# A change to a kernel

A Trainium2 kernel in Tile. Each change is traced through the code before it is run; then its result is given, and at the end why.

## The inputs

From the reference program:

~~~python
D_MODEL = 1024
BATCH = 1
SEQ = 256
DEPTH = 2
HEAD_DIM = 64
N_NSA_HEADS = 8
N_NSA_KV = 2
NSA_GROUP = N_NSA_HEADS // N_NSA_KV
N_FOX_HEADS = 8
MIX_WIDTH = (N_NSA_HEADS + N_FOX_HEADS) * HEAD_DIM
N_BRANCH = 3
CMP_LEN = 32
CMP_STRIDE = 16
CMP_HIDDEN = 256
SEL_BLOCK = 64
SEL_TOPK = 16
WINDOW = 512
Q_BLOCK = 128
SEL_Q_BLOCK = 32
ROPE_THETA = 500000.0
ROPE_DIMS = HEAD_DIM // 4
D_FF = 4 * D_MODEL
NORM_EPS = 1e-6
NEG_INF = -1e30
FORCED_SCORE = 1e4
NSA_Q_COLS = N_NSA_HEADS * HEAD_DIM
KV_COLS = N_NSA_KV * HEAD_DIM
NSA_GATE_COLS = N_NSA_HEADS * N_BRANCH
FOX_COLS = N_FOX_HEADS * HEAD_DIM
FOX_F_COLS = N_FOX_HEADS
COL_SIZES = (NSA_Q_COLS, KV_COLS, KV_COLS, KV_COLS, KV_COLS, KV_COLS, KV_COLS, NSA_GATE_COLS, FOX_COLS, FOX_COLS, FOX_COLS, FOX_F_COLS)
IN_COLS = NSA_Q_COLS + 6 * KV_COLS + NSA_GATE_COLS + 3 * FOX_COLS + FOX_F_COLS
kernel_name = "nsa_fox_hymba_sandwich_trunk"
_drawn_inputs = setup_inputs
def setup_inputs(seed: int = 0) -> dict:
    key = jax.random.key(seed)
    ks = jax.random.split(key, 22)
    f32 = jnp.float32
    nrm = lambda k, shape, fan_in: jax.random.normal(k, shape, f32) * (fan_in ** -0.5)
    small = lambda k, shape, sc: sc * jax.random.normal(k, shape, f32)
    gain = lambda k: 1.0 + 0.05 * jax.random.normal(k, (DEPTH, D_MODEL), f32)
    cmp_in = CMP_LEN * HEAD_DIM
    return {
        "x": jax.random.normal(ks[0], (BATCH, SEQ, D_MODEL), f32),
        "w_in": nrm(ks[1], (DEPTH, D_MODEL, IN_COLS), D_MODEL),
        "b_nsa_gate": small(ks[2], (DEPTH, NSA_GATE_COLS), 0.01),
        "b_forget": jax.random.uniform(ks[3], (DEPTH, N_FOX_HEADS), f32, minval=1.0, maxval=6.0),
        "cmp_pos_k": small(ks[4], (DEPTH, CMP_LEN, HEAD_DIM), 0.1),
        "cmp_w1_k": nrm(ks[5], (DEPTH, cmp_in, CMP_HIDDEN), cmp_in),
        "cmp_b1_k": small(ks[6], (DEPTH, CMP_HIDDEN), 0.01),
        "cmp_w2_k": nrm(ks[7], (DEPTH, CMP_HIDDEN, HEAD_DIM), CMP_HIDDEN),
        "cmp_b2_k": small(ks[8], (DEPTH, HEAD_DIM), 0.01),
        "cmp_pos_v": small(ks[9], (DEPTH, CMP_LEN, HEAD_DIM), 0.1),
        "cmp_w1_v": nrm(ks[10], (DEPTH, cmp_in, CMP_HIDDEN), cmp_in),
        "cmp_b1_v": small(ks[11], (DEPTH, CMP_HIDDEN), 0.01),
        "cmp_w2_v": nrm(ks[12], (DEPTH, CMP_HIDDEN, HEAD_DIM), CMP_HIDDEN),
        "cmp_b2_v": small(ks[13], (DEPTH, HEAD_DIM), 0.01),
        "w_out": nrm(ks[14], (DEPTH, MIX_WIDTH, D_MODEL), MIX_WIDTH),
        "w_up": nrm(ks[15], (DEPTH, D_MODEL, D_FF), D_MODEL),
        "w_down": nrm(ks[16], (DEPTH, D_FF, D_MODEL), D_FF),
        "g_pre_mix": gain(ks[17]),
        "g_post_mix": gain(ks[18]),
        "g_pre_mlp": gain(ks[19]),
        "g_post_mlp": gain(ks[20]),
    }
def setup_inputs(seed=0):
    import zlib
    import numpy as np
    out = dict(_drawn_inputs(seed))
    spreads = {}
    factors = {'b_nsa_gate': 26.762,
     'cmp_pos_k': 6.475,
     'cmp_b1_k': 64.0,
     'cmp_b2_k': 64.0,
     'cmp_b1_v': 8.0,
     'cmp_b2_v': 5.165}
    for name, (base, spread) in spreads.items():
        noise = np.random.default_rng([zlib.crc32(name.encode()), seed]).standard_normal(out[name].shape)
        drawn = base * np.exp(spread * noise) if base else spread * noise
        out[name] = __import__('jax').numpy.asarray(drawn.astype(out[name].dtype))
    for name, factor in factors.items():
        out[name] = (out[name] * factor).astype(out[name].dtype)
    return out
~~~

## The kernel

This version passes the check below. Parts that the changes do not touch are left out, as marked.

~~~python
import collections
import heapq
from contextlib import ExitStack, contextmanager
import numpy as np
import concourse.bass as bass
import concourse.tile as tile
from concourse import mybir
F32 = mybir.dt.float32
F32R = mybir.dt.float32r
AF = mybir.ActivationFunctionType
OP = mybir.AluOpType
PSUM = bass.MemoryType.PSUM
P = 128
D = 1024
S = 256
NT = 2
DEPTH = 2
HD = 64
FF = 4096
NIN = 2848
NEG = -1e30
LASTK = 4
LANE = 0.9
PASSES = 4
LANDING = 2500.0
SLACK, LATE = {"vector": 20, "scalar": 20}, 2000
RAMP = {0: 250, 1: 420}
WAIT = 0.7
WARM = (256, 256, 256, 256, 128)
ENTER, LEAVE = 90, 200
SEQ = [(2, 0), (2, 1), (2, 2), (2, 3), (3, 0), (3, 1), (3, 2), (3, 3)]
EVKEY = 1
FIRSTS = [(k, k + 1) for k in range(8)]
NFIRST = 768
HOLD = 300
REACH = 40
UPK = 7
TOK, WBUFS, RBUFS = 6, 7, 9
LOAD_LEAD, SPLIT_LEAD = 12, 1
OPERANDS = ("whi", "wlo", "xT", "act0", "act1", "qT", "kx0", "kx1", "raw", "gain", "tok", "rl",
            "pr", "prT", "x0", "x1", "fV", "hs", "cs", "pcT", "vbig", "vS", "vW", "kstk", "kstv", "rT")
EPS = 1e-6
CHUNKS = [(512, 1024), (1024, 1312), (0, 512), (1312, 1824), (1824, 2336), (2336, 2848)]
TURNED = ((0, 3), (1, 3), (0, 4), (1, 4))
SEGS = ((0, 128, 0), (128, 384, 1))
GELU_C = 1.5957691216057308
C_ID, C_ROPE, C_SID, C_TRI, C_MASK, C_CM, C_M01, C_SEL, C_HALF, C_REST, C_END = np.cumsum(
    [0, 128, 64, 32, 256, 256, 32, 32, 8, 2, 2]).tolist()
def constants():
    c = np.zeros((P, C_END), np.float32)
    i = np.arange(P)
    c[:, C_ID:C_ID + P] = np.eye(P)
    causal = np.where(i[None, :] <= i[:, None], 0.0, NEG)
# ... lines 54 to 68 left out
    for j in range(2):
        c[j * HD:j * HD + HD, C_HALF + j] = 1.0
    c[:, C_REST] = i // 32 % 2
    c[:, C_REST + 1] = 1 - i // 32 % 2 * 2
# ... lines 73 to 95 left out
    flat = [n for names in left for n in names]
# ... lines 97 to 100 left out
    def __init__(self, pool, shape, dtype, name, tag, bufs, psum):
        self.pool, self.shape, self.dtype, self.name, self.tag, self.bufs = pool, shape, dtype, name, tag, bufs
        self.psum, self.real = psum, None
        self.size = int(np.prod(shape[1:]))
        self.writes, self.reads, self.ops = [], [], 0
class View:
    def __init__(self, buf, p, ix, dtype, chain=()):
        self.buf, self.p, self.ix, self.dtype, self.chain = buf, p, ix, dtype, chain
    @property
    def shape(self):
        return [self.p[1] - self.p[0]] + list(self.ix.shape)
    def _with(self, step, p=None, ix=None, dtype=None):
        return View(self.buf, p or self.p, self.ix if ix is None else ix, dtype or self.dtype, self.chain + (step,))
    def __getitem__(self, key):
        key = key if isinstance(key, tuple) else (key,)
        a, b, _ = key[0].indices(self.p[1] - self.p[0])
        return self._with(lambda ap: ap[key], (self.p[0] + a, self.p[0] + b), self.ix[key[1:]])
    def rearrange(self, pattern, **sizes):
        return self._with(lambda ap: ap.rearrange(pattern, **sizes), ix=_regroup(self.ix, pattern, sizes))
    def to_broadcast(self, shape):
        return self._with(lambda ap: ap.to_broadcast(shape), ix=np.broadcast_to(self.ix, shape[1:]))
    def bitcast(self, dtype):
        return self._with(lambda ap: ap.bitcast(dtype), dtype=dtype)
    def partition_broadcast(self, n):
        return self._with(lambda ap: ap.partition_broadcast(n))
    def mask(self):
        m = np.zeros(self.buf.size, bool)
        m[self.ix.ravel()] = True
        return m
    def resolve(self):
        ap = self.buf.real
        for step in self.chain:
            ap = step(ap)
        return ap
# ... lines 135 to 137 left out
class Recorder:
    def __init__(self, nc, tc):
        self.nc, self.tc = nc, tc
        self.ops, self.stages, self.fifo, self.key, self.hot, self.lane, self.group = [], [], {}, None, False, None, None
        self.after = None
        for e in ("tensor", "vector", "scalar", "gpsimd", "sync"):
            setattr(self, e, _Engine(self, e))
    def tile(self, pool, shape, dtype, name, tag=None, bufs=1, psum=False):
        tag = tag or name
        b = Buf(pool, shape, dtype, name, (id(pool), tag), bufs, psum)
        b.label = tag
        return View(b, (0, shape[0]), np.arange(b.size).reshape(shape[1:]), dtype)
    @contextmanager
    def stretch(self):
        self.group = []
        yield
        parts, self.group = self.group, None
        self.add("tensor", "stretch", (parts[0][1][0], parts[0][1][1], parts), {})
    def add(self, engine, name, args, kw):
        if self.group is not None:
            assert engine == "tensor"
# ... lines 159 to 161 left out
        op.engine, op.name, op.args, op.kw = engine, name, args, kw
# ... lines 163 to 167 left out
        for _, a, k in args[2] if name == "stretch" else [(name, args, kw)]:
# ... lines 169 to 174 left out
        op.bufs = []
# ... lines 176 to 179 left out
            def against(entries):
                for o, p, q, bank in entries:
                    if o is not op and o not in deps and (
                            (bank and engine == "tensor") or
                            (p[0] < v.p[1] and v.p[0] < p[1] and (m & q).any())):
                        deps[o] = _latency(o, op)
# ... lines 186 to 256 left out
    def schedule(self):
# ... lines 258 to 260 left out
        for op in self.ops:
            op.missing, op.ready, op.start = len(op.deps), 0.0, None
            for b in op.bufs:
                left[b] = b.ops
        waiting = {e: [] for e in ("tensor", "vector", "scalar", "gpsimd", "sync")}
        busy = dict.fromkeys(waiting, 0.0)
        bus, tiled, loads = 0.0, (P, P), 0
# ... lines 268 to 271 left out
        def estimate(op, memo):
            if op not in memo:
                memo[op] = max(op.ready, t, busy[op.engine] if op.urgent else 0)
                if op.missing > 6 or not op.urgent or not fits(op):
                    memo[op] = 1e12
                elif op.missing:
                    memo[op] = max([memo[op]] + [estimate(d, memo) + d.cost + lat for d, lat in op.deps.items()
                                                 if d.start is None])
            return memo[op]
        def fits(op):
            taken = {}
            for b in op.bufs:
                if b not in live:
                    n = taken.get(b.tag, 0)
                    if free[b.tag] <= n or self.fifo[b.tag][head[b.tag] + n] is not b:
                        return False
                    taken[b.tag] = n + 1
            return True
# ... lines 290 to 292 left out
        while events:
# ... lines 294 to 298 left out
            for e, ops in waiting.items():
                while busy[e] <= t:
                    best = None
                    for op in ops:
                        if op.ready <= t and (best is None or (best.urgent, -best.rank) < (op.urgent, -op.rank)) and fits(op):
                            best = op
                    if best is None:
                        break
                    if e == "tensor" and best.small and not small_last and not best.urgent and t < best.ready + HOLD:
                        more = [op for op in ops if op.ready <= t and fits(op)]
                        if sum(op.small for op in more) < 2:
                            best = min((op for op in more if not op.small), key=lambda op: op.rank, default=best)
                    if e == "tensor" and small_last and not best.urgent and not best.small:
                        more = [op for op in ops if op.small and op.ready <= t and op.rank < best.rank + REACH and fits(op)]
                        best = min(more, key=lambda op: op.rank, default=best)
                    if not best.urgent and e != "tensor" and not force:
                        q = hot[e]
                        while q and q[0].start is not None:
                            q.popleft()
                        memo = {}
                        if any(estimate(op, memo) < t + WAIT * best.cost for op in list(q)[:4] if op.start is None and fits(op)):
                            break
                    ops.remove(best)
                    for b in best.bufs:
                        if b not in live:
                            live.add(b)
                            free[b.tag] -= 1
                            head[b.tag] += 1
                    best.start = t
                    out.append(best)
                    if e == "sync":
                        busy[e] = t + 450
                        bus = max(bus, t + 1150) + best.cost + RAMP.get(loads, 0)
                        best.end = bus + 900 + (LATE if loads >= len(FIRSTS) else 0)
                        loads += 1
                    else:
                        busy[e] = best.end = t + best.cost
                        small_last = best.small if e == "tensor" else small_last
                        if e == "tensor" and best.tile != tiled:
                            busy[e] = best.end = best.end + (tiled == (P, P)) * ENTER + (tiled != (P, P)) * LEAVE
                            tiled = best.tile
                    count += 1
                    heapq.heappush(events, (busy[e], count, None))
                    for b in best.bufs:
                        left[b] -= 1
                        if not left[b]:
                            count += 1
                            heapq.heappush(events, (best.end + (260 if b.psum else 150), count, b.tag))
                    for s in best.succs:
                        s.ready = max(s.ready, t, best.end + s.deps[best])
                        s.missing -= 1
                        if not s.missing:
                            waiting[s.engine].append(s)
                            count += 1
                            heapq.heappush(events, (s.ready, count, None))
            force = not events and len(out) < len(self.ops)
            if force:
                heapq.heappush(events, (t + 100, 0, None))
        assert len(out) == len(self.ops), (len(out), len(self.ops))
        return out
    def emit(self):
        with self.tc.manual_schedule():
            for op in self.order():
                for b in op.bufs:
                    b.real = b.real if b.real is not None else b.pool.tile(b.shape, b.dtype, name=b.name, tag=b.label, bufs=b.bufs)
                real = lambda v: v.resolve() if isinstance(v, View) else v
                for name, args, kw in op.args[2] if op.name == "stretch" else [(op.name, op.args, op.kw)]:
                    getattr(getattr(self.nc, op.engine), name)(
                        *[real(v) for v in args], **{k: real(v) for k, v in kw.items()})
class _Engine:
    def __init__(self, rec, engine):
        self.rec, self.engine = rec, engine
    def __getattr__(self, name):
        return lambda *args, **kw: self.rec.add(self.engine, name, args, kw)
def _tile(op):
    up = lambda n: next(m for m in (32, 64, P) if n <= m)
    lhsT = op.args[1]
    return (P, P) if op.name == "transpose" else (up(lhsT.shape[0]), up(int(np.prod(lhsT.shape[1:]))))
def _latency(a, b):
    if a.engine == "sync":
        return 50.0
    if a.engine == b.engine == "tensor":
        return 0.0
    if a.engine == "tensor":
        return 360.0 if b.name == "tensor_tensor_reduce" else 200.0
    if b.engine == "tensor":
        return 260.0 if a.engine == "vector" else 230.0
    return 130.0 if a.engine == "vector" else 145.0
def _product(name, args, side):
    n = int(np.prod(args[0].shape[1:]))
    rounded = args[1].dtype == F32R
    if name == "transpose":
        return 85.0 if rounded else 109.0
    if side > 1:
        return n / 2.4 + 20 if rounded else n / 0.6 + (60 if n >= 256 else 11)
    return max(118.0, n / 2.4 + (14 if n > 256 else 13)) if rounded else max(220.0, n / 0.6 + 7)
def _cost(op, views):
    out = op.args[0] if op.args else op.kw["out"]
    n = int(np.prod(out.shape[1:]))
    part = 100 * (out.shape[0] < P)
    if op.engine == "gpsimd":
        return 200 + 0.72 * n + 10 * int(np.prod(out.shape[1:-1]))
    if op.engine == "sync":
        v = views[0][1]
        return v.shape[0] * int(np.prod(v.shape[1:])) * 4 / 360.0
    if op.engine == "tensor":
        if op.name == "stretch":
            side = P // min(op.tile)
            return sum(_product(*x[:2], side) for x in op.args[2][::side])
        return _product(op.name, op.args, 1)
    if op.engine == "vector":
        if op.name == "reciprocal":
            return 60 + 6.5 * n
        if op.name == "tensor_reduce":
            n = int(np.prod(op.args[1].shape[1:]))
        fast = op.name in ("tensor_copy", "tensor_scalar", "memset") and not any(v.buf.psum for _, v in views)
        aps = sum(isinstance(v, View) for v in op.args[2:4]) if op.name == "tensor_scalar" else int(
            op.name == "scalar_tensor_tensor" and isinstance(op.args[2], View))
        return 68 + part + 64 * aps + n * (0.52 if fast else 1.04) + 10 * (op.name == "tensor_tensor_reduce")
    src = op.args[1]
    aps = sum(isinstance(op.kw.get(k), View) for k in ("bias", "scale", "accum_out"))
    return n / 1.2 + (55 if src.buf.psum else 92) + 93 * aps
class Weights:
    def __init__(self, nc, tile, units):
        self.nc, self.tile, self.units = nc, tile, units
        self.raw, self.marks = {}, []
    def load(self, i):
        kind, shape, src = self.units[i]
        self.raw[i] = self.tile([P] + shape, F32, name="w1" if kind == "raw" else "wraw", tag="raw", bufs=RBUFS)
        self.nc.sync.dma_start(self.raw[i], src)
    def get(self, i):
        nc, marks = self.nc, self.marks
        assert len(marks) == i
        marks.append(len(nc.ops))
        if i not in self.raw:
            nc.key = marks[max(i - LOAD_LEAD, 0)]
            self.load(i)
        kind, shape, src = self.units[i]
        raw = self.raw.pop(i)
        nc.key = None
        if kind == "raw":
            return raw
        nc.key = marks[max(i - SPLIT_LEAD, 0)]
        hi = self.tile([P] + shape, F32R, name="whi", tag="whi", bufs=WBUFS)
        lo = self.tile([P] + shape, F32R, name="wlo", tag="wlo", bufs=WBUFS)
        for j in range(shape[0]) if i < len(FIRSTS) else [slice(None)]:
            if i > 1:
                nc.scalar.activation(hi[:, j], raw[:, j], AF.Copy)
            else:
                nc.vector.tensor_copy(hi[:, j], raw[:, j])
            nc.vector.tensor_sub(lo[:, j], raw[:, j], hi[:, j].bitcast(F32))
        nc.key = None
        return hi, lo
def body(tc, A, consts_in, out):
    with ExitStack() as ctx:
        sb = {False: ctx.enter_context(tc.tile_pool(name="ops", bufs=1))}
        sb[True] = ctx.enter_context(tc.tile_pool(name="sb", bufs=1))
        pp = ctx.enter_context(tc.tile_pool(name="pp", bufs=1, space=PSUM))
        dram = ctx.enter_context(tc.tile_pool(name="dram", bufs=1, space=bass.MemoryType.DRAM))
        tc.nc.scalar.preload_act_table_set("natural_log_exp_and_others")
        rec = Recorder(tc.nc, tc)
        trunk(rec, A, consts_in, out, sb, pp, dram)
        rec.emit()
def trunk(nc, A, consts_in, out, sbp, pp, dram):
    def tile(shape, dtype, name, tag=None, bufs=1):
        return nc.tile(sbp[(tag or name) not in OPERANDS], shape, dtype, name, tag, bufs)
    def psum(tag):
        return nc.tile(pp, [P, 512], F32, tag, tag, {"acc": 2, "x": 2, "s": 3, "o": 1}[tag], psum=True)
    def small(shape, name, bufs=2):
        return tile(shape, F32, name=name, tag=name, bufs=bufs)
    units, index = [], {}
    def add_unit(key, shape, src, kind="split"):
        index[key] = len(units)
        units.append((kind, shape, src))
    PARTS = [(0, 2), (2, 4), (4, 6), (6, 8)]
    FIRST = FIRSTS
    parts_of = lambda l, c: FIRST if (l, c) == (0, 0) else PARTS
    RIDES = {}
# ... lines 477 to 479 left out
    for l in range(DEPTH):
        at = 0
# ... lines 482 to 498 left out
        wd = A["w_down"][l].rearrange("(k p) n -> p k n", p=P)
        def up_units(fc):
            for q in range(4):
                if fc:
                    add_unit((l, "up", fc, q), [8, P], A["w_up"][l, 4 * (fc - 1) + q])
                else:
                    add_unit((l, "up", fc, q), [2, 512], wu0[:, 2 * q:2 * q + 2])
        up_units(0)
        for fc in range(8):
# ... lines 508 to 511 left out
    W = Weights(nc, tile, units)
    def weight(*key):
        return W.get(index[key])
    tokt = lambda name: tile([P, 512], F32, name=name, tag="tok", bufs=TOK)
    X = [tile([P, D], F32, name=f"x{t}") for t in range(NT)]
    cst = tile([P, C_END], F32, name="cst")
    ident = cst[:, C_ID:C_ID + P]
    xin = A["x"][0].rearrange("(t p) d -> t p d", p=P)
    gcol = small([P, 8], "gcol", 1)
    both = tile([P, 2, D], F32, name="first", tag="gain")
# ... lines 522 to 537 left out
    nc.after = nc.ops[-1]
    def load_rest():
        for t in range(NT):
            for n in range(2):
                nc.sync.dma_start(X[t][:, n * 512:n * 512 + 512], xin[t][:, n * 512:n * 512 + 512])
        nc.sync.dma_start(cst[:, :C_TRI], consts_in[:, :C_TRI])
    load_rest()
    nc.after = None
    warm = nc.nc.const_aps.tensor(0.0, [P, S])
    ps = psum("o")
# ... lines 548 to 557 left out
    for t in range(NT):
        nc.vector.memset(lf[t], 0.0)
    def load_gains(*rows):
        g = tile([P, 2, D], F32, name="gains", tag="gain")
        for i, (name, l) in enumerate(rows):
            nc.sync.dma_start(g[:, i, :], A[name][l].partition_broadcast(P))
        return [g[:, i, :] for i in range(2)]
    def load_params(l):
        bias = small([P, 32], "bias")
        nc.sync.dma_start(bias, A["bias"][l].partition_broadcast(P))
        w2t = small([P, 560], "w2", 1)
        nc.sync.dma_start(w2t[:, :550], A["w2"][l])
        w2 = w2t[:, :512].rearrange("p (s c j d) -> p s c j d", s=2, c=2, j=2)
        return w2t[:, 512:550], bias, {"k": w2[:, 0], "v": w2[:, 1]}
    def mm3(ps, a, b, start, stop, check=True):
        for j, (u, v) in enumerate(((0, 0), (0, 1), (1, 0))):
            nc.tensor.matmul(ps, a[u], b[v], start=start and j == 0, stop=stop and j == 2,
                             skip_group_check=not check)
    def split(src, dst):
        nc.scalar.activation(dst[0], src, AF.Copy)
        nc.vector.tensor_sub(dst[1], src, dst[0].bitcast(F32))
    def rsqrt_sum(a, b, eps=EPS, last=False):
        w = small([P, 5], "rsqrt", 6)
        c, d, y, t, r = (w[:, i:i + 1] for i in range(5))
# ... lines 582 to 584 left out
        nc.scalar.activation(y, y, AF.Exp, scale=-0.5)
# ... lines 586 to 592 left out
    def squares_of_x(t, tag):
        ssq = small([P, 2], tag + "s")
        for n in range(2):
            junk = small([P, 512], "rl")
            nc.scalar.activation(junk, X[t][:, half(n)], AF.Square, scale=1.0 / 32.0, accum_out=ssq[:, n:n + 1])
        return ssq[:, 0:1], ssq[:, 1:2]
    def new_xT():
        both = tile([P, 8, 2, S], F32R, name="xT", bufs=1)
        return [both[:, :, j, :] for j in range(2)] + [both]
    half = lambda n: slice(n * 512, n * 512 + 512)
    def to_xT(t, n, xg, xT):
        ps = psum("s")
        with nc.stretch():
            for k in range(4):
                nc.tensor.transpose(ps[:, k * P:k * P + P], xg[:, k * P:k * P + P], ident)
        split(ps.rearrange("p (k n) -> p k n", k=4), [y[:, 4 * n:4 * n + 4, t * P:t * P + P] for y in xT[:2]])
    def pre_gain(g_post, g_next):
        xo = []
        for t in range(NT):
            xo.append(tile([P, D], F32, name="xo", tag="qT", bufs=3))
            nc.vector.tensor_mul(xo[t], X[t], g_next)
        nc.vector.tensor_mul(g_next, g_next, g_post)
        return g_next, xo
    def sandwich(t, acc, g_post, pre=None, xT=None, eps=EPS, store=None):
        sq = small([P, 2], "sq")
        m, mg = [None, None], [None, None]
        def times(name, n, gain):
            y = tokt(name)
            nc.vector.tensor_mul(y, acc[n], gain[:, half(n)])
            return y
# ... lines 623 to 652 left out
    def rope(dst, src, t, nh):
        o = C_ROPE + 32 * t
        cc = cst[:, None, o:o + 16].to_broadcast([P, nh, 16])
        ns = cst[:, None, o + 16:o + 24].to_broadcast([P, nh, 8])
        sn = cst[:, None, o + 24:o + 32].to_broadcast([P, nh, 8])
        t1 = small([P, 8, 16], "rope1", 1)[:, :nh, :]
        t2 = small([P, 8, 16], "rope2", 1)[:, :nh, :]
        nc.vector.tensor_mul(t1[:, :, 0:8], src[:, :, 8:16], ns)
        nc.vector.tensor_mul(t1[:, :, 8:16], src[:, :, 0:8], sn)
        nc.vector.tensor_mul(t2, src[:, :, 0:16], cc)
        nc.vector.tensor_add(dst[:, :, 0:16], t2, t1)
    qT_tile = lambda name: tile([P, 4, S], F32, name=name, tag="qT", bufs=3)
    heads = lambda x: x.rearrange("p (h d) -> p h d", d=HD)
    xT = new_xT()
    def first_xT(k):
        hi, lo = (y[:, k, :] for y in xT[:2])
        g = (gcol if k else gcol0)[:, k:k + 1]
        nc.scalar.activation(hi, xTk[k], AF.Copy, scale=g)
        nc.vector.scalar_tensor_tensor(lo, xTk[k], g, hi.bitcast(F32), op0=OP.mult, op1=OP.subtract)
        if k == 0:
            nc.vector.tensor_copy(gcol, gcol0)
    ident_r = tile([P, P], F32R, name="identr")
    r_mix = [None, None]
    carry = None
    for l in range(DEPTH):
# ... lines 678 to 686 left out
        vS, vW, fV, gate = ([None] * 2 for _ in range(4))
        gates = small([P, NT, 24], "gate")
        T = {}
        oT = {}
        accs = {}
        def dup(dst, src, r):
            nc.scalar.activation(dst.rearrange("p (h j d) -> p h j d", j=2, d=HD),
                                 heads(src)[:, :, None, :].to_broadcast([P, src.shape[1] // HD, 2, HD]),
                                 AF.Copy, scale=r)
        def evac0(t, ps):
            r = r_mix[t]
            kv_tok[t] = tokt("kv_tok")
            dup(kv_tok[t], ps[:, 0:256], r)
            kS[t] = tile([P, 256], F32, name="kS", tag="kSW", bufs=3)
            dup(kS[t], ps[:, 256:384], r)
            vS[t] = small([P, 128], "vS")
            nc.vector.tensor_scalar(vS[t], ps[:, 384:512], r, None, op0=OP.mult)
            rope(heads(kS[t]), heads(kS[t]), t, 4)
# ... lines 705 to 726 left out
        def evac2(t, ps):
            q_tok[t] = tokt("q_tok")
            nc.scalar.activation(q_tok[t], ps, AF.Copy, scale=r_mix[t])
            q_rot[t] = tile([P, 8, 2, HD], F32R, name="q_rot", tag="qT", bufs=3)
            hi, lo = q_rot[t][:, :, 0, :], q_rot[t][:, :, 1, :]
            q = heads(tokt("q"))
            nc.vector.tensor_scalar(q, heads(ps), r_mix[t], None, op0=OP.mult)
            rope(q, heads(q_tok[t]), t, 8)
            nc.scalar.activation(hi, q, AF.Copy)
            nc.vector.tensor_sub(lo, q, hi.bitcast(F32))
        def evac5(t, ps):
            fV[t] = tile([P, 512], F32, name="fV", tag="fV", bufs=2)
            nc.scalar.activation(fV[t], ps, AF.Copy, scale=r_mix[t])
        def transpose_into(dst, src, t, eng):
            ps = psum("s")
            for j in range(4):
                nc.tensor.transpose(ps[:, j * P:j * P + P], src[:, j * P:j * P + P], ident)
            o = dst[:, :, t * P:t * P + P]
            i = ps.rearrange("p (j n) -> p j n", j=4)
            if eng:
                nc.scalar.activation(o, i, AF.Copy)
            else:
                nc.vector.tensor_copy(o, i)
        def k_transpose(br, src):
            ps = psum("s")
            with nc.stretch():
                for g in range(2):
                    for t in range(NT):
                        nc.tensor.transpose(ps[:, g * S + t * P:g * S + t * P + P], src[t][:, g * P:g * P + P], ident)
            split(ps.rearrange("p (g n) -> p g n", g=2), [y[:, :, br, :] for y in kx])
# ... lines 757 to 783 left out
                T["hs" + s] = tile([P, 256], F32, name="hs")
                nc.vector.tensor_copy(T["hs" + s], T["hid"][:, :256])
# ... lines 786 to 789 left out
                nc.tensor.matmul(pT[:, c * 32:c * 32 + 32], T["hs" + s][:, c * P:c * P + P],
                                 cst[:, C_SID:C_SID + 32], start=True, stop=True)
# ... lines 792 to 802 left out
        def hidden_gelu(s):
            u, z = T["gu" + s], T["gz" + s]
            nc.vector.tensor_scalar(z, z, 1.0, None, op0=OP.add)
            nc.vector.reciprocal(z, z)
            h = small([P, 2, 32], "gh")
            nc.vector.tensor_mul(h, u, z)
            T["gh" + s] = h
        def by_half(dst, ps, bias):
            for g in range(2):
                nc.vector.scalar_tensor_tensor(dst[:, g], ps[:, None, 16 * g:16 * g + 16].to_broadcast([P, 2, 16]),
                                               par["smT"][:, bias:bias + 1],
                                               cst[:, C_HALF:C_HALF + 2, None].to_broadcast([P, 2, 16]), op0=OP.add, op1=OP.mult)
        def compressed_k():
            ps = psum("s")
            for c in range(2):
                nc.tensor.matmul(ps[:, 0:32], par["w2"]["k"][:, c].rearrange("p j d -> p (j d)"), T["ghk"][:, c, :],
                                 start=c == 0, stop=c == 1)
            by_half(kbd, ps, 36)
        def compressed_v():
            ps = psum("s")
            for c in range(2):
                nc.tensor.matmul(ps[:, 0:32], par["w2"]["v"][:, c].rearrange("p j d -> p (j d)"), T["ghv"][:, c, :],
                                 start=c == 0, stop=c == 1)
            vt = small([P, 2, 2, 16], "vt", 1)
            by_half(vt, ps, 37)
            x = vt.rearrange("p g j n -> p g (j n)")[:, :, None, :].to_broadcast([P, 2, 2, 32])
            hi, lo = (vrep[:, :, b:b + 2].rearrange("p g a j n -> p g a (j n)") for b in (0, 2))
            nc.scalar.activation(hi, x, AF.Copy)
            nc.vector.tensor_sub(lo, x, hi.bitcast(F32))
        def compressed_vT():
            ps = psum("s")
            for g in range(2):
                nc.tensor.transpose(ps[:, g * P:g * P + P].bitcast(F32R),
                                    vrep[:, g].rearrange("p a j n -> p (a j n)"), ident_r)
            T["vbig"] = tile([P, 2, P], F32R, name="vbig")
            nc.scalar.activation(T["vbig"], ps[:, :S].rearrange("p (g d) -> p g d", g=2), AF.Copy)
        b8 = lambda x: x.to_broadcast([P, NT, 8, 16])
        block_row = lambda o: b8(cst[:, o:o + 32].rearrange("p (t n) -> p t n", t=NT)[:, :, None, :])
        def compressed_scores():
            T["cps"] = ps = psum("s")
            for p in range(4):
                nc.tensor.matmul(ps[32 * p:32 * p + 32, :S], kbd[:, p // 2].rearrange("p j n -> p (j n)"),
                                 T["qT"][:, p, :], start=True, stop=True, tile_position=(0, 32 * p))
# ... lines 846 to 872 left out
        def compressed_T():
            T["pcT"] = []
            for g in range(2):
                ps = psum("s")
                for a in range(2):
                    for t in range(NT):
                        nc.tensor.transpose(ps[:, a * S + t * P:a * S + t * P + P].bitcast(F32R),
                                            T["pcs"][t][:, 2 * g + a].rearrange("p b n -> p (b n)"), ident_r)
                T["pcT"].append(tile([P, 512], F32R, name="pcT", tag="tok", bufs=TOK))
                nc.scalar.activation(T["pcT"][g], ps, AF.Copy)
        def forget_sums():
            ps = psum("s")
            f = [x.rearrange("p a b -> p (a b)") for x in lf]
            nc.tensor.matmul(ps[:, :S], f[0], cst[:, C_TRI:C_TRI + S], start=True, stop=False)
            nc.tensor.matmul(ps[:, P:S], f[1], cst[:, C_TRI:C_TRI + P], start=False, stop=True)
            cum = small([P, S], "cs", 1)
            nc.scalar.activation(cum, ps[:, :S], AF.Copy)
            T["cum"] = nc.tile(dram, [8, 384], F32, name="sums", bufs=2)
            for o, n in ((0, P), (P, S)):
                nc.sync.dma_start(T["cum"][:, o:o + n], cum[0:8, :n])
        def forget_bias(pair):
            b = tile([P, 2, 384], F32, name="bias", tag="raw", bufs=RBUFS)
            nc.sync.dma_start(b, T["cum"][2 * pair:2 * pair + 2, :].partition_broadcast(P))
            for o in (0, 2 * P):
                nc.gpsimd.affine_select(out=b[:, :, o:o + P], in_=b[:, :, o:o + P], pattern=[[0, 2], [-1, P]],
                                        compare_op=OP.is_ge, fill=NEG, base=0, channel_multiplier=1)
            T["fb", pair] = b
        def in_chunk(c, evac, by_token=False):
            n = CHUNKS[c][1] - CHUNKS[c][0]
            parts = parts_of(l, c)
            begin = len(nc.ops)
            ps = [None, None]
            ws = {}
            def piece(t, k, hi, lo, k0):
                if k == 0:
                    ps[t] = psum("o" if by_token and t == 0 else "x" if c in (0, 2) else "acc")
                mm3(ps[t][:, :n], [y[:, k, t * P:t * P + P] for y in xT[:2]], (hi[:, k - k0, :], lo[:, k - k0, :]),
                    k == 0, k == 7)
# ... lines 911 to 987 left out
        def row_scales():
            ps = psum("s")
            for t in range(NT):
                nc.tensor.matmul(ps[:, t * P:t * P + P], r_mix[t].to_broadcast([P, P]), ident, start=t == 0, stop=t == 1,
                                 skip_group_check=True)
            T["r"] = small([P, S], "rT", 1)
            nc.scalar.activation(T["r"], ps[:, :S], AF.Copy)
        def out_k(k, ts=(0, 1), w=None):
            hi, lo = w or weight(l, "out", k)
            kind = "nsa" if k < 4 else "fox"
            for t in ts:
                for n in range(2):
                    if k == 0:
                        accs[t, n] = psum("x" if t == 0 else "acc")
                    mm3(accs[t, n], [oT[kind, j][:, k % 4, t * P:t * P + P] for j in range(2)],
                        (hi[:, 0, half(n)], lo[:, 0, half(n)]), k == 0, k == 7)
                    yield
        done = set()
        def stream():
            def part(name, gen):
                yield from gen
                done.add(name)
# ... lines 1010 to 1014 left out
            for k in range(LASTK):
                while ("o", k) not in done or "nsa" not in done:
                    yield "wait"
                yield from part(("out", k), out_k(k))
        st_gen = stream()
        def step():
            lane, nc.lane = nc.lane, None
            r = next(st_gen, "end")
            nc.lane = lane
            return r
        def fill(n):
            for _ in range(n):
                if step() in ("wait", "end"):
                    return
        def fill_to(name):
            while name not in done:
                assert step() not in ("wait", "end")
        def fox_scores(pair):
            ps = [psum("s") for _ in range(2)]
            rows = [slice(par * HD, par * HD + HD) for par in range(2)]
            with nc.stretch():
                for o, n, q0 in ((0, 128, 0), (128, 256, 128)):
                    for par, h in enumerate(rows):
                        nc.tensor.matmul(ps[par][:, o:o + n], T["fqT"][h, pair, q0:q0 + P], T["fkT"][h, pair, 0:n],
                                         start=o == 0, stop=o > 0, skip_group_check=True)
            return [(x[:, 0:128], x[:, 128:384]) for x in ps]
        def nsa_scores(e):
            pair, par = e[1:3]
            g = pair // 2
            q = T["qS"][:, 2 * pair + par, :]
            ps = [psum("s"), psum("x")]
            for t, n in ((0, P), (1, S)):
                for j in range(2):
                    nc.tensor.matmul(ps[t][:, :2 * n].rearrange("p (b n) -> p b n", b=2), q[:, t * P:t * P + P],
                                     kx[j][:, g, :, 0:n], start=j == 0, stop=j == 1)
            return [(ps[0][:, br * P:br * P + P], ps[1][:, br * S:br * S + S]) for br in range(2)]
        def scores(e):
# ... lines 1052 to 1056 left out
            else:
                if br == 1:
                    T["sc"] = nsa_scores(e)
                ps = T["sc"][br - 1]
            p = small([P, 384], "pr", 3)
            st = small([P, 4], "st", 4)
            for a, b, t in SEGS:
                nc.vector.tensor_tensor_reduce(
                    out=p[:, a:b], in0=ps[t], in1=T["fb", pair][:, par, a:b] if kind == "fox" else
                    cst[:, C_MASK + 256 - (b - a):C_MASK + 256], op0=OP.add, op1=OP.min,
                    scale=-0.125, scalar=3.0e38, accum_out=st[:, t:t + 1])
            for a, b, t in SEGS:
                nc.scalar.activation(p[:, a:b], p[:, a:b], AF.Exp, scale=-1.0, bias=st[:, t:t + 1],
                                     accum_out=st[:, 2 + t:3 + t])
            return p, st
        def scale(e, p, st):
            kind, pair, par, br = e[:4]
            nc.vector.reciprocal(st[:, 2:4], st[:, 2:4])
            for a, b, t in SEGS:
                if kind == "fox":
                    nc.vector.tensor_scalar(p[:, a:b], p[:, a:b], st[:, 2 + t:3 + t], None, op0=OP.mult)
                else:
                    c = 3 * (2 * pair + par) + br
                    nc.vector.tensor_scalar(p[:, a:b], p[:, a:b], st[:, 2 + t:3 + t], gate[t][:, c:c + 1],
                                            op0=OP.mult, op1=OP.mult)
        def probs_T(p, eng, e):
            ps = psum("s")
            with nc.stretch():
                for a in (0, 128, 256):
                    nc.tensor.transpose(ps[:, a:a + P], p[:, a:a + P], ident)
            kind, pair, par, br = e
            if kind == "nsa" and pair % 2:
                if br == 1:
                    T["prX"] = tile([P, 4, S], F32, name="prX", tag=f"act{par}", bufs=2).rearrange("p b n -> p (b n)")
                pT = T["prX"][:, (br - 1) * 384:br * 384]
            else:
                pT = small([P, 384], "prT", 6)
            if eng:
                nc.scalar.activation(pT, ps[:, :384], AF.Copy)
            else:
                nc.vector.tensor_copy(pT, ps[:, :384])
            return pT
        def pv(o, pairs, alone):
            with nc.stretch():
                for q, terms in enumerate(pairs):
                    for i, (pT, V, cols) in enumerate(terms):
                        for kb in range(2):
                            for par in range(2):
                                h = slice(par * HD, par * HD + HD)
                                c = cols[par]
                                if kb == 0:
                                    nc.tensor.matmul(o[h, q * S:q * S + S], V[0][:, c:c + HD], pT[par][:, 0:S],
                                                     start=alone and q == 0 and i == 0, stop=False, skip_group_check=True)
                                else:
                                    nc.tensor.matmul(o[h, q * S + P:q * S + S], V[1][:, c:c + HD], pT[par][:, S:S + P],
                                                     start=False, stop=i == len(terms) - 1,
                                                     skip_group_check=True)
        def o_evac(o, kind, pair):
            if (kind, 0) not in oT:
                for j in range(2):
                    oT[kind, j] = tile([P, 4, S], F32R, name="oT", tag=f"act{j}", bufs=2)
            split(o.rearrange("p (b n) -> p b n", b=2), [oT[kind, j][:, pair - 1:pair + 1, :] for j in range(2)])
            for x in (pair - 1, pair):
                done.add(("o", x + (0 if kind == "nsa" else 4)))
# ... lines 1121 to 1153 left out
        def q_transpose(t, n):
            ps = psum("s")
            for j in range(4):
                nc.tensor.transpose(ps[:, j * P:j * P + P].bitcast(F32R),
                                    q_rot[t][:, 4 * n + j].rearrange("p j d -> p (j d)"), ident_r)
            o = T["qS"][:, 4 * n:4 * n + 4, t * P:t * P + P]
            i = ps.rearrange("p (j n) -> p j n", j=4)
            if n:
                nc.scalar.activation(o, i, AF.Copy)
            else:
                nc.vector.tensor_copy(o, i)
# ... lines 1165 to 1172 left out
        hidden_gelu("k")
        fill(1)
        compressed_k()
        flat = [("nsa", pair, par, br) for pair in range(4) for par in range(2) for br in (1, 2)]
        flat += [("fox", pair, par, 0) for pair in range(4) for par in range(2)]
        side = {0: lambda: fill_to("c3"), 1: compressed_exp, 2: lambda: (compressed_scale(), hidden_T("v")),
                3: lambda: (compressed_T(), hidden_gelu("v")),
                6: compressed_v, 7: compressed_vT, 14: lambda: fill_to("c4"), 17: lambda: fill_to("c5")}
        st = {}
        pTs = {}
        o = None
        nc.lane = len(nc.ops)
        for i in range(len(flat) + 4):
            if 0 <= i - 1 < len(flat):
                scale(flat[i - 1], *st[i - 1])
            if i < len(flat):
                if 14 <= i < 22 and i % 2 == 0:
                    forget_bias(i // 2 - 7)
                st[i] = scores(flat[i])
                if i == 15:
                    done.add("nsa")
                    g_post, g_pre2 = load_gains(("g_post_mix", l), ("g_pre_mlp", l))
            fill(1)
            if i in side:
                side[i]()
                fill(1)
            if 0 <= i - 2 < len(flat):
                pTs[flat[i - 2]] = probs_T(st.pop(i - 2)[0], 1, flat[i - 2])
            fill(1)
            j = i - 3
            if 0 <= j < len(flat) and flat[j][2] == 1 and flat[j][3] != 1:
                kind, pair, par, br = flat[j]
                if pair % 2:
                    o = psum("o")
                    if br:
                        nc.tensor.matmul(o, T["vbig"][:, pair // 2], T["pcT"][pair // 2], start=True, stop=False,
                                         skip_group_check=True)
                    cols = lambda q: [(q // 2) * HD] * 2 if br else [2 * q * HD, 2 * q * HD + HD]
                    pv(o, [[([pTs.pop((kind, q, x, b)) for x in range(2)], (fV, vS, vW)[b], cols(q))
                            for b in ((1, 2) if br else (0,))] for q in (pair - 1, pair)], not br)
                    o_evac(o, kind, pair)
            if i >= 12 or i % 2:
# ... lines 1215 to 1218 left out
        pre = pre_gain(g_post, g_pre2)
        wl = [weight(l, "out", k) for k in range(LASTK, 8)]
        xT = new_xT()
        def out_last(t, n):
            for k in range(LASTK, 8):
                hi, lo = wl[k - LASTK]
                mm3(accs[t, n], [oT["fox", j][:, k % 4, t * P:t * P + P] for j in range(2)],
                    (hi[:, 0, half(n)], lo[:, 0, half(n)]), False, k == 7)
        def urgent(gen):
            nc.hot = True
            next(gen)
            nc.hot = False
        steps = [sandwich(t, [accs[t, 0], accs[t, 1]], g_post, pre, xT) for t in range(NT)]
        out_last(0, 0)
        out_last(0, 1)
# ... lines 1234 to 1237 left out
        urgent(steps[1])
        nc.stages.append(len(nc.ops))
        last_l = l == DEPTH - 1
        g_post2, gpre = load_gains(("g_post_mlp", l), *([] if last_l else [("g_pre_mix", l + 1)]))
        if not last_l:
            params = load_params(l + 1)
        epss = []
        def row_factors():
            for t in range(NT):
                a, b = squares_of_x(t, "rp")
                x = small([P, 2], "epsr", 4)
                nc.vector.scalar_tensor_tensor(x[:, 0:1], a, EPS, b, op0=OP.add, op1=OP.add)
                nc.vector.scalar_tensor_tensor(x[:, 1:2], x[:, 0:1], EPS, x[:, 0:1], op0=OP.mult, op1=OP.mult)
                epss.append(x[:, 1:2])
        def up(fc, then=None):
            a = [tile([P, 4, S], F32R, name="aT", tag=f"act{j}", bufs=2) for j in range(2)]
            for b in (0, 2):
                ws = [weight(l, "up", fc, b + i) for i in range(2)]
                two = [psum("s") for _ in range(2)]
                for ps, (hi, _) in zip(two, ws):
                    for k in range(8):
                        nc.tensor.matmul(ps, hi[:, k, :], xT[2][:, k].rearrange("p j n -> p (j n)"), start=k == 0,
                                         stop=False, skip_group_check=True)
                for ps, (_, lo) in zip(two, ws):
                    for k in range(8):
                        nc.tensor.matmul(ps[:, S:], lo[:, k, :], xT[0][:, k, :], start=False, stop=k == 7,
                                         skip_group_check=True)
                if then is not None and b == 0:
                    then()
                h = tokt("h")
                for i, ps in enumerate(two):
                    d = h[:, i * S:i * S + S]
                    nc.scalar.activation(d, ps[:, S:], AF.Copy)
                    nc.vector.tensor_add(d, ps[:, :S], d)
                rl = small([P, 512], "rl")
                nc.scalar.activation(rl, h, AF.Relu)
                nc.vector.tensor_mul(h, rl, rl)
                d = [y[:, b:b + 2, :].rearrange("p b n -> p (b n)") for y in a]
                nc.scalar.activation(d[0], rl, AF.Square)
                nc.vector.tensor_sub(d[1], h, d[0].bitcast(F32))
            return a
        def up0():
            a = [tile([P, 4, S], F32R, name="aT", tag=f"act{j}", bufs=2) for j in range(2)]
            ws = [None] * 4
            h2 = [None, None]
            def products(t, ps, k0, k1):
                for k in range(k0, k1):
                    if ws[k // 2] is None:
                        ws[k // 2] = weight(l, "up", 0, k // 2)
                    w = ws[k // 2]
                    mm3(ps, [y[:, k, t * P:t * P + P] for y in xT[:2]], [y[:, k % 2, :] for y in w], k == 0, k == 7)
            def square(t, ps):
                rl = small([P, 512], "rl")
                nc.scalar.activation(rl, ps, AF.Relu)
                h2[t] = tokt("h2")
                nc.vector.scalar_tensor_tensor(h2[t], ps, 0.0, rl, op0=OP.max, op1=OP.mult)
            def turn(t):
                ps = psum("s")
                for b in range(4):
                    nc.tensor.transpose(ps[:, b * P:b * P + P], h2[t][:, b * P:b * P + P], ident)
                split(ps.rearrange("p (b n) -> p b n", b=4), [y[:, :, t * P:t * P + P] for y in a])
            ps0 = psum("s")
# ... lines 1300 to 1308 left out
            products(1, ps1, 4, 8)
            square(1, ps1)
            return a, lambda: turn(1)
        ys = {}
        act, then = up0()
        for fc in range(8):
            if fc < 7:
                nxt = up(fc + 1, then)
                then = None
            if fc == 0:
                row_factors()
            def down(t, n, k, w):
                if fc == 0 and k == 0:
                    ys[t, n] = psum("x" if t == 0 else "acc")
                mm3(ys[t, n], [act[j][:, k, t * P:t * P + P] for j in range(2)],
                    (w[0][:, 0, half(n)], w[1][:, 0, half(n)]), fc == 0 and k == 0, fc == 7 and k == 3)
            if fc < 7:
                for k in range(4):
                    w = weight(l, "dn", fc, k)
                    for t in range(NT):
                        for n in range(2):
                            down(t, n, k, w)
                act = nxt
                continue
            pre = None
            if not last_l:
                xT = new_xT()
                pre = pre_gain(g_post2, gpre)
            ws = [None] * 4
            steps = [sandwich(t, [ys[t, 0], ys[t, 1]], g_post2, pre, xT, epss[t],
                              out[0].rearrange("(t p) d -> t p d", p=P)[t] if last_l else None) for t in range(NT)]
            for t in range(NT):
                for n in range(2):
                    for k in range(4):
                        if ws[k] is None:
                            ws[k] = weight(l, "dn", fc, k)
                        down(t, n, k, ws[k])
                    if t == 1 and n == 0 and not last_l:
                        urgent(steps[0])
# ... lines 1348 to 1350 left out
_BIG = ["x", "w_in", "cmp_w1_k", "cmp_w1_v", "w_out", "w_up", "w_down",
# ... lines 1352 to 1367 left out
    rows = np.concatenate([a["cmp_pos_k"].reshape(DEPTH, 16, P), a["cmp_pos_v"].reshape(DEPTH, 16, P),
                           a["cmp_b1_k"].reshape(DEPTH, 2, P), a["cmp_b1_v"].reshape(DEPTH, 2, P),
                           np.concatenate([a["cmp_b2_k"]] * 2 + [a["cmp_b2_v"]] * 2, axis=1).reshape(DEPTH, 2, P)], axis=1)
# ... lines 1371 to 1379 left out
def kernel(**inputs):
# ... lines 1381 to 1384 left out
    for name, a in layouts({k: np.asarray(v) for k, v in inputs.items()}).items():
        arrays[f"in_{name}_dram"] = a
        aps[name] = nc.dram_tensor(f"in_{name}_dram", a.shape, F32, kind="ExternalInput").ap()
    out = nc.dram_tensor("out_0_dram", (1, S, D), F32, kind="ExternalOutput").ap()
# ... lines 1389 to 1393 left out
~~~

## The check

Each version is built for the chip and then run in the instruction-level simulator with its race detector on. The run must end, and the outputs must be finite and agree with the reference within bounds. A version can fail by a data race, a semaphore race, a deadlock, NaN or inf, wrong values, a read of memory that it has not written, or a refusal by the build. The simulator fills memory that was never written with NaN and refuses most reads of bytes that still belong to an earlier tile. Tile gives a tile its slot at its first write; tiles of one tag take their slots in the order in which the code first writes them, while other ready work may be reordered; a deadlock over slots is found when the kernel is built.

## Change 1, to the kernel above

~~~diff
--- before.py
+++ after.py
@@ -405,7 +405,7 @@
         if op.name == "stretch":
             side = P // min(op.tile)
             return sum(_product(*x[:2], side) for x in op.args[2][::side])
-        return _product(op.name, op.args, 1)
+        return _product(op.name, op.args, 1) / (P // op.tile[0])
     if op.engine == "vector":
         if op.name == "reciprocal":
             return 60 + 6.5 * n
@@ -1249,23 +1249,28 @@
                 nc.vector.scalar_tensor_tensor(x[:, 0:1], a, EPS, b, op0=OP.add, op1=OP.add)
                 nc.vector.scalar_tensor_tensor(x[:, 1:2], x[:, 0:1], EPS, x[:, 0:1], op0=OP.mult, op1=OP.mult)
                 epss.append(x[:, 1:2])
+        HALVES = [slice(h * HD, h * HD + HD) for h in range(2)]
+        def rotate():
+            for r in range(4):
+                for h, rows in enumerate(HALVES):
+                    yield r, (r + 2 * h) % 4, rows
         def up(fc, then=None):
             a = [tile([P, 4, S], F32R, name="aT", tag=f"act{j}", bufs=2) for j in range(2)]
+            ws = [weight(l, "up", fc, b) for b in range(4)]
+            four = [psum("s") for _ in range(3)] + [psum("o")]
+            for k in range(8):
+                for r, b, rows in rotate():
+                    nc.tensor.matmul(four[b], ws[b][0][rows, k, :], xT[2][rows, k].rearrange("p j n -> p (j n)"),
+                                     start=k == 0 and r < 2, stop=False, skip_group_check=True)
+            for k in range(8):
+                for r, b, rows in rotate():
+                    nc.tensor.matmul(four[b][:, S:], ws[b][1][rows, k, :], xT[0][rows, k, :], start=False,
+                                     stop=k == 7 and r > 1, skip_group_check=True)
+            if then is not None:
+                then()
             for b in (0, 2):
-                ws = [weight(l, "up", fc, b + i) for i in range(2)]
-                two = [psum("s") for _ in range(2)]
-                for ps, (hi, _) in zip(two, ws):
-                    for k in range(8):
-                        nc.tensor.matmul(ps, hi[:, k, :], xT[2][:, k].rearrange("p j n -> p (j n)"), start=k == 0,
-                                         stop=False, skip_group_check=True)
-                for ps, (_, lo) in zip(two, ws):
-                    for k in range(8):
-                        nc.tensor.matmul(ps[:, S:], lo[:, k, :], xT[0][:, k, :], start=False, stop=k == 7,
-                                         skip_group_check=True)
-                if then is not None and b == 0:
-                    then()
                 h = tokt("h")
-                for i, ps in enumerate(two):
+                for i, ps in enumerate(four[b:b + 2]):
                     d = h[:, i * S:i * S + S]
                     nc.scalar.activation(d, ps[:, S:], AF.Copy)
                     nc.vector.tensor_add(d, ps[:, :S], d)
@@ -1318,16 +1323,21 @@
             if fc == 0:
                 row_factors()
             def down(t, n, k, w):
-                if fc == 0 and k == 0:
-                    ys[t, n] = psum("x" if t == 0 else "acc")
                 mm3(ys[t, n], [act[j][:, k, t * P:t * P + P] for j in range(2)],
-                    (w[0][:, 0, half(n)], w[1][:, 0, half(n)]), fc == 0 and k == 0, fc == 7 and k == 3)
+                    (w[0][:, 0, half(n)], w[1][:, 0, half(n)]), False, fc == 7 and k == 3, check=False)
             if fc < 7:
+                if fc == 0:
+                    for t in range(NT):
+                        for n in range(2):
+                            ys[t, n] = psum("x" if t == 0 else "acc")
                 for k in range(4):
                     w = weight(l, "dn", fc, k)
-                    for t in range(NT):
-                        for n in range(2):
-                            down(t, n, k, w)
+                    for u, v in ((0, 0), (0, 1), (1, 0)):
+                        for r, b, rows in rotate():
+                            t, n = b // 2, b % 2
+                            nc.tensor.matmul(ys[t, n], act[u][rows, k, t * P:t * P + P], w[v][rows, 0, half(n)],
+                                             start=fc == 0 and k == 0 and u + v == 0 and r < 2, stop=False,
+                                             skip_group_check=True)
                 act = nxt
                 continue
             pre = None
~~~

### Trace

1. Hunks in order.
 - `_cost`: a single tensor op's cost is divided by `P // op.tile[0]`. Scheduler estimate only.
 - `up`: `HALVES` and `rotate()` are new. Four weights are taken first. `four` is three "s" banks and one "o" bank. Each K=128 product becomes two K=64 products, on partitions 0-63 and 64-127. `then()` moves behind all products and before the evacuation.
 - `down`: the `ys` banks (two "x", two "acc") are allocated up front at `fc == 0`. For fc 0 to 6 the products are halved in the same way. For fc 7 `mm3` stays, with `start` False and `check=False`.

2. Shapes. `ws[b][0]` is [128, 8, 128], so `[rows, k, :]` is [64, 128]. `xT[2][rows, k]` is [64, 2, 256], flattened to 512 columns, which is one 2 KiB bank. In `down`, `act[u][rows, k, t*P:...]` is [64, 128] and `w[v][rows, 0, half(n)]` is [64, 512]. Both operands start at partition 0 or both at 64. `View.__getitem__` takes a slice first and indices after, which these are. `fox_scores` already forms 64-row, 128-column tiles. Every output starts at partition 0. The operands are legal.

3. Rotation by hand, as (r, b, rows): (0,0,low), (0,2,high), (1,1,low), (1,3,high), (2,2,low), (2,0,high), (3,3,low), (3,1,high). Every bank meets each half once, so each k is summed completely. The second loop adds lo·hi into columns 256-511, after which `d = ps[:, S:]` plus `ps[:, :S]` is the same sum as before.

4. Does `start` fall once per bank, on its first write? `start=k == 0 and r < 2` marks 0 low, 2 high, 1 low and 3 high, the first four writes. Writes with r = 2 and 3 come second in each bank. `stop` with `r > 1` at k = 7 is each bank's last write. In `down`, `u + v == 0` restricts `start` to the first term. The Trainium skill's PSUM page says that `first_mm` clears the bits of the whole bank in the written quadrants; M = 128 covers all four, so the other half then accumulates. The scheduler keeps the order inside a bank through `(bank and engine == "tensor")` and the mask overlap. Values close as right.

5. Can the slots deadlock? `four` takes all three "s" slots, and `then()` at fc = 0 calls `turn(1)`, whose `psum("s")` is a fourth. It must wait for a bank of `four` to be evacuated. The evacuation is written later, but the recorder reorders, and it needs only `h`, `rl` and `a`. "tok" has 6 slots, with one held by `h2[1]` and two by the `h` tiles. "rl" has 2. `a` is the second of two `act` slots, beside the tile of `up0`. None of these waits on `turn(1)`, so one "s" comes free and `turn(1)` proceeds.

6. First writes in tag "s" come in the order four[0], four[2], four[1], unlike the `tile()` order. `emit` creates real tiles as scheduled ops touch them, and `fits` holds the schedule to `self.fifo`. Its filling lies in left-out lines of `add`; `Recorder.tile` does not fill it. For "x" the order is ys[0,0], ys[0,1]; for "acc" ys[1,0], ys[1,1]. No inversion appears.

7. The second `act` reuse: the evacuation of `up(2)` needs the tile of `up0` released, that is, `down` at fc = 0 finished. That needs `turn(1)`, which precedes the banks of `up(2)` in "s". `down` uses only "x" and "acc". No cycle closes.

8. Weights: `W.get` asserts `len(marks) == i`. Units for one fc are added for q = 0..3, and the new list takes b = 0..3 in that order. Four pairs are live against `WBUFS` 7. Later dn weights need one at a time, and the last fc holds four. This closes. The "o" bank: the attention users release it in `o_evac`; whether `up0` uses it lies in left-out lines, but such a user would precede and release without `four`.

9. Row tiles and banks. Bank 0 is written by the low row tile (position 0) and the high row tile (position 5); the other banks likewise. Does anything order these two? The Trainium skill's PSUM page states that different row tiles may not access one bank at the same time, that software must synchronise them, and that measured violations raise the collision error or give wrong sums. In Tile, two TensorE instructions get queue order only; the one stated exception to its bank safety is two writes from different row tiles into one bank, where each row tile is to have its own PSUM tile. The changed lines give both row tiles one PSUM tile: `four[b]` with both `rows`, and `ys[t, n]` with both.

10. Does the rotation itself keep them apart in time? In written order at N = 512 warm, low→0 streams from 0 to about 213 ns, low→1 from there, and high→0 only after high→2 and high→3, near 430 ns. The Trainium skill's TensorE page has matmuls start and end in program order, so low→0 has drained by then. In exactly this order no two tiles meet in a bank. That is timing, with no wait.

11. Is this order kept? The new products are not inside `nc.stretch()`, unlike `fox_scores` and `pv`. Each is a separate op that the scheduler picks by readiness and rank. At fc = 0 `turn(1)` is now delayed until `four` is being evacuated, so the t = 1 operands of `down` can be missing while t = 0 is ready. Then only banks 0 and 1 offer ops: 0 low, 1 low, 0 high, 1 high. High→0 is issued right behind low→1, with its row tile idle, so it starts about 4 ns after low→0 stops streaming. The margin shrinks from a whole product to a few nanoseconds.

12. With a single bank ready, as when only `ws[0]` or only one "s" slot is available, the order would be 0 low, 0 high. These can run together, about 4 ns apart, in one bank. The `HOLD` test asks for two ready ops before small work begins, yet how `small` is set is left out, and once `small_last` holds nothing keeps the alternation. Whether this extreme occurs depends on left-out `order`.

13. `fox_scores` differs: `ps[par]` gives each row tile its own bank. `pv` shares a bank, but between column tiles (`o[h, ...]`), which the Trainium skill allows. So the passing code settles nothing for the shared bank.

14. Fc = 7: `mm3` runs full-height products into the same `ys`, with `start` False on bits set at fc = 0, and last `stop` at k = 3. This closes for values.

15. Weighing: values, slots, weights and shapes close. The riskiest access is the pair of row tiles writing one PSUM bank, held apart only by issue distance, which the list scheduler may shorten. If the checker demands an ordering rather than a time gap, it fails on the first `up`; if it looks at actual overlap, the written rotation can survive. The forecast is a PSUM bank conflict between row tiles, with a substantial chance of a pass.

Verdict before the run: it fails with a data race (chance of passing: 46 in 100).

### Result

The version failed with a data race.

~~~text
PsumBankConflict: PSUM bank conflict (core 0): PE WRITE(s_1900) and the earlier PE WRITE(s_1900) both use PSUM bank 5, partitions 0-31, and nothing orders them: the earlier instruction is PE instruction #761 and engine PE is only synchronized with PE instructions through #747. PSUM collision: two Tensor Engine matmuls from different row tiles (stationary operands at SBUF partitions 64 and 0, tiling mode 64x128) write the same PSUM bank quadrant (partitions 0-127 and 0-127) without ordering. The PE array runs different row tiles of one tiling mode concurrently; on trn2 this is NRT error 1004 (PSUM_COLLISION) at 4 or more fp32 columns per matmul and silently wrong sums at 1-2 columns.
Prior Instruction I-1901 :  PE Matmult out=[dt.float32@s_1900_set:[[512, 128], [1, 512]]] in=[dt.float32r@xT_1758_set+262144:[[4096, 64], [1, 512]], dt.float32r@whi_1804_set+65536:[[1024, 64], [1, 128]]] start_tensor_calc=True stop_tensor_calc=False tile_size=(64, 128) tile_position=(64, 0) 
Current Instruction I-1904 :  PE Matmult out=[dt.float32@s_1900_set:[[512, 128], [1, 512]]] in=[dt.float32r@xT_1758_set:[[4096, 64], [1, 512]], dt.float32r@whi_1804_set:[[1024, 64], [1, 128]]] start_tensor_calc=False stop_tensor_calc=False tile_size=(64, 128) tile_position=(0, 0) 
~~~

## Trying a fix

Steps 9 and 11 found this fault: the earlier I-1901, stationary operand at partition 64, and the current I-1904, at 0, both write s_1900 in bank 5. Each row tile needs its own bank. `up` can have four; `down` would need eight, so only its halving goes.

~~~diff
--- before.py
+++ after.py
@@ -1251,28 +1251,29 @@
                 epss.append(x[:, 1:2])
         HALVES = [slice(h * HD, h * HD + HD) for h in range(2)]
-        def rotate():
-            for r in range(4):
-                for h, rows in enumerate(HALVES):
-                    yield r, (r + 2 * h) % 4, rows
         def up(fc, then=None):
             a = [tile([P, 4, S], F32R, name="aT", tag=f"act{j}", bufs=2) for j in range(2)]
-            ws = [weight(l, "up", fc, b) for b in range(4)]
-            four = [psum("s") for _ in range(3)] + [psum("o")]
-            for k in range(8):
-                for r, b, rows in rotate():
-                    nc.tensor.matmul(four[b], ws[b][0][rows, k, :], xT[2][rows, k].rearrange("p j n -> p (j n)"),
-                                     start=k == 0 and r < 2, stop=False, skip_group_check=True)
-            for k in range(8):
-                for r, b, rows in rotate():
-                    nc.tensor.matmul(four[b][:, S:], ws[b][1][rows, k, :], xT[0][rows, k, :], start=False,
-                                     stop=k == 7 and r > 1, skip_group_check=True)
-            if then is not None:
-                then()
             for b in (0, 2):
+                ws = [weight(l, "up", fc, b + i) for i in range(2)]
+                four = [psum("s") for _ in range(3)] + [psum("o")]
+                for k in range(8):
+                    for i in range(2):
+                        for r, rows in enumerate(HALVES):
+                            nc.tensor.matmul(four[2 * i + r], ws[i][0][rows, k, :],
+                                             xT[2][rows, k].rearrange("p j n -> p (j n)"),
+                                             start=k == 0, stop=False, skip_group_check=True)
+                for k in range(8):
+                    for i in range(2):
+                        for r, rows in enumerate(HALVES):
+                            nc.tensor.matmul(four[2 * i + r][:, S:], ws[i][1][rows, k, :], xT[0][rows, k, :],
+                                             start=False, stop=k == 7, skip_group_check=True)
+                if then is not None and b == 0:
+                    then()
                 h = tokt("h")
-                for i, ps in enumerate(four[b:b + 2]):
+                for i in range(2):
+                    low, high = four[2 * i:2 * i + 2]
                     d = h[:, i * S:i * S + S]
-                    nc.scalar.activation(d, ps[:, S:], AF.Copy)
-                    nc.vector.tensor_add(d, ps[:, :S], d)
+                    nc.scalar.activation(d, low[:, S:], AF.Copy)
+                    for part in (low[:, :S], high[:, S:], high[:, :S]):
+                        nc.vector.tensor_add(d, part, d)
                 rl = small([P, 512], "rl")
                 nc.scalar.activation(rl, h, AF.Relu)
@@ -1325,5 +1326,5 @@
             def down(t, n, k, w):
                 mm3(ys[t, n], [act[j][:, k, t * P:t * P + P] for j in range(2)],
-                    (w[0][:, 0, half(n)], w[1][:, 0, half(n)]), False, fc == 7 and k == 3, check=False)
+                    (w[0][:, 0, half(n)], w[1][:, 0, half(n)]), fc == 0 and k == 0, fc == 7 and k == 3)
             if fc < 7:
                 if fc == 0:
@@ -1333,10 +1334,7 @@
                 for k in range(4):
                     w = weight(l, "dn", fc, k)
-                    for u, v in ((0, 0), (0, 1), (1, 0)):
-                        for r, b, rows in rotate():
-                            t, n = b // 2, b % 2
-                            nc.tensor.matmul(ys[t, n], act[u][rows, k, t * P:t * P + P], w[v][rows, 0, half(n)],
-                                             start=fc == 0 and k == 0 and u + v == 0 and r < 2, stop=False,
-                                             skip_group_check=True)
+                    for t in range(NT):
+                        for n in range(2):
+                            down(t, n, k, w)
                 act = nxt
                 continue
~~~

Every bank in `up` now receives one row tile only, whatever order the scheduler picks, and evacuation adds the two partial sums with one PSUM input per instruction. Reuse of a bank by the other row tile waits for its readers. `down` returns to full-height products in four banks. The demand stays at eight banks. The remaining risk is a slot cycle around `turn(1)`, which needs an "s" bank after all three are taken; the evacuation before it needs none. A pass is likely. Chance of passing: 85 in 100.

The patched version passed the check.

The pass bears out separate PSUM tiles per row tile as a cure: `low` and `high` meet only in the evacuation. It gives up the halving in `down` and the rounds of four weights, so more goes than the "only its halving" of the try, and it brings two extra adds per output in `up`. It does not bear out step 11, which the cause cites. In "the evacuation before it", the code puts `then()` first. The patched version was not run on a chip.

## Why change 1 failed

The Trainium skill's PSUM page decides the case: different row tiles may not access one bank at the same time, and software must synchronise them. Tile gives two TensorE writes only queue order, which does not cover row tiles.

Before the change the products in `up` and `down` covered all 128 rows, so one row tile wrote each bank.

Overlap on a chip gives error 1004 or wrong sums, as the skill page measured. Whether this spacing overlaps there is not run.

The trace in hindsight. Step 9 decided it. The result settles the doubt of step 15: the checker demands an ordering and does not accept distance in time. The printed ids show that the scheduler did not keep the written rotation: only two ids lie between I-1901 and I-1904, too few for low→1 and high→3, each the first write of a new tile; the particular orders feared in steps 11 and 12 are neither shown nor ruled out. Both of those steps rested on left-out scheduling lines, as did part of step 6; part of step 8 rested on left-out lines of `up0`. Step 10's spacing argument remains a timing estimate, not run on a chip. Step 9 also named the same sharing in `ys[t, n]`. The patched version has neither: `up` keeps its halves in separate tiles, and `down` is back at full height.

To carry over. When a full-height product is split over row tiles, check that each row tile has its own PSUM tile or a real wait between them; putting other matmuls between the two writes is not an ordering.
